# A change to a kernel

A Trainium2 kernel in raw Bass. Each change is traced through the code before it is run; then its result is given, and at the end why.

## The inputs

From the reference program:

~~~python
D_MODEL = 1024
BATCH = 1
SEQ = 256
DEPTH = 1
MIX_WIDTH = D_MODEL
POOL_WIDTH = MIX_WIDTH // 2
POOL_WINDOWS = (2, 4, 8, 16)
N_POOL_GROUPS = len(POOL_WINDOWS)
POOL_GROUP_DIM = POOL_WIDTH // N_POOL_GROUPS
ATTN_WIDTH = MIX_WIDTH - POOL_WIDTH
HEAD_DIM = 64
N_ATTN_HEADS = ATTN_WIDTH // HEAD_DIM
DILATED_BRANCHES = ((128, 1), (512, 4), (2048, 16))
ATTN_BLOCK = 128
IN_WIDTH = POOL_WIDTH + 3 * ATTN_WIDTH
N_REL_BUCKETS = 32
REL_MAX_EXACT = N_REL_BUCKETS // 2
REL_MAX_DISTANCE = 2048
N_EXPERTS = 32
TOP_K = 4
D_EXPERT = D_MODEL
SWIGLU_LIMIT = 7.0
SWIGLU_ALPHA = 1.702
MOE_BLOCK = 128
PLE_DIM = 256
NORM_EPS = 1e-6
NEG_INF = -1e30
DEPTH_2 = 2
EPS = 1e-6
ROPE_THETA = 10000.0
NEG_INF_2 = -1e30
D_FF = 2816
N_BRANCH = 3
MIX_WIDTH_2 = 512
MLA_HEADS = 8
MLA_Q_RANK = 256
MLA_KV_RANK = 128
MLA_NOPE = 64
MLA_ROPE = 32
MLA_V = 64
MLA_QK = MLA_NOPE + MLA_ROPE
ATTN_BLOCK_Q = 128
GDN_HEADS = 4
GDN_DK = 128
GDN_DV = 128
GDN_CONV = 4
GDN_CHUNK = 64
MOBA_HEADS = 8
def setup_inputs(seed=0):
    out = dict(first_inputs(seed))
    for name, value in second_inputs(seed + 1).items():
        if name != "x":
            out[name + "_2"] = value
    return out
def setup_inputs(seed=0):
    import zlib
    import numpy as np
    out = dict(_drawn_inputs(seed))
    spreads = {}
    factors = {'b_gate_up': 8.0,
     'b_down': 8.0,
     'g_ple': 5.631,
     'ffa_norm_2': 4.241,
     'mix_norm_2': 3.331,
     'mla_cq_norm_2': 8.0,
     'mla_ckv_norm_2': 8.0,
     'mla_q_norm_2': 8.0,
     'mla_k_norm_2': 8.0,
     'gdn_out_norm_2': 7.176,
     'moba_q_norm_2': 8.0,
     'moba_k_norm_2': 8.0,
     'ffb_norm_2': 5.158}
    for name, (base, spread) in spreads.items():
        noise = np.random.default_rng([zlib.crc32(name.encode()), seed]).standard_normal(out[name].shape)
        drawn = base * np.exp(spread * noise) if base else spread * noise
        out[name] = jnp.asarray(drawn.astype(out[name].dtype))
    for name, factor in factors.items():
        out[name] = (out[name] * factor).astype(out[name].dtype)
    return out
~~~

## The kernel

This version passes the check below. Parts that the changes do not touch are left out, as marked.

~~~python
import concourse.bass as bass
from concourse import mybir
from concourse.alu_op_type import AluOpType as ALU
from contextlib import ExitStack, contextmanager
from itertools import chain
import numpy as np
F32 = mybir.dt.float32
I32 = mybir.dt.int32
F32R = mybir.dt.float32r
ACT = mybir.ActivationFunctionType
AX = mybir.AxisListType
P = 128
S, D = 256, 1024
NT, KC = S // P, D // P
EPS = 1e-6
NEG = -1e30
H, V = 8, 64
# ... lines 18 to 21 left out
SLOTS, EXTRA_SLOTS = 6, 2
# ... lines 23 to 48 left out
MLA_D, MOBA_D, FIRST_D = 96, 64, 64
GH = 4
def columns(widths):
    at, out = 0, {}
    for name, w in widths:
        out[name] = (at, at + w)
# ... lines 55 to 61 stand in the diff
LVEC = columns([("conv", 48), ("c_norm", 3), ("q_norm", 96), ("k_norm", 96), ("qn_col", 1), ("kn_col", 1), ("out_norm", P),
                ("moba_q", 64), ("moba_k", 64), ("a_log", GH), ("dt", GH)])
POOL_WORDS = 4 * NT * S
SILU_TMP, ZEROS, STATS, SCRATCH = 2048, 17700, 18804, 19172
RAW_SLOTS, SPLIT_SLOTS = 4, 3
LAYER_COUNT = {
# ... lines 68 to 76 left out
        self.count, self.at = list(start), {}
    def add(self, key, bank):
        self.at[key] = (bank, self.count[bank])
        self.count[bank] += 1
class Core:
    def __init__(self, nc, ctx):
# ... lines 83 to 86 left out
        self.const = sb("const", [P, CONST["all"][1]])
# ... lines 88 to 95 left out
        self.bank = [ctx.enter_context(nc.psum_tensor(f"bank{b}", [P, 512], F32)) for b in range(8)]
# ... lines 97 to 120 left out
    def c(self, name, w=None):
        a, b = CONST[name]
        return self.const[:, a:b]
# ... lines 124 to 127 left out
        at = FVEC["all"][1] - 3 * KC + (0, None, KC)[n]
        return self.fvec[:, at:at + KC]
    def final_columns(self):
        at = FVEC["all"][1] - KC
# ... lines 132 to 135 left out
    def s(self, at, *shape):
        n = int(np.prod(shape))
        v = self.scratch[:, at:at + n]
        if len(shape) == 1:
            return v
        names = "abcd"[:len(shape)]
        return v.rearrange(f"p ({' '.join(names)}) -> p {' '.join(names)}", **dict(zip(names, shape)))
# ... lines 143 to 146 left out
        self.part, self.uses = part, self.parts[part]
# ... lines 148 to 162 left out
        before = self.part * LAYER_COUNT[name] if self.part in range(LAYERS) else 0
# ... lines 164 to 166 left out
    def claim(self, pe, key):
        b, k = self.uses.at[key]
        assert self.claimed[b] == k, key
        self.claimed[b] += 1
        if k:
            pe.wait_ge(self.bank_free[b], k)
        return self.bank[b], self.bank_full[b]
# ... lines 174 to 182 left out
    def filled(self, eng, key):
        b, k = self.uses.at[key]
        eng.wait_ge(self.bank_full[b], k + 1)
        return self.bank[b], self.bank_free[b]
    def evacuated(self, eng, *keys):
        for key in keys:
            b, k = self.uses.at[key]
            eng.wait_ge(self.bank_free[b], k + 1)
def part(bank, *shape):
    n = int(np.prod(shape))
    names = "abc"[:len(shape)]
    return bank[:, 0:n].rearrange(f"p ({' '.join(names)}) -> p {' '.join(names)}", **dict(zip(names, shape)))
# ... lines 195 to 207 left out
def bc(ap, shape):
    return ap.to_broadcast(shape)
# ... lines 210 to 220 left out
def norm_dve(k, dve, link, n, gain, power=0):
# ... lines 222 to 226 left out
    for half in range(2):
        for t in range(NT):
            b, free = k.filled(dve, ("norm", n, t, half))
            nc.vector.tensor_tensor(k.hT[:, 4 * half:4 * half + 4, t * P:(t + 1) * P], part(b, 4, P),
                                    bc(gain[:, 4 * half:4 * half + 4].unsqueeze(2), [P, 4, P]), ALU.mult).then_inc(free, 1)
# ... lines 232 to 240 left out
                last = nc.tensor.transpose(b[:, j * P:(j + 1) * P], k.h[:, t, c * P:(c + 1) * P], k.c("ident"))
# ... lines 242 to 247 left out
        self.qk, self.ident = k.s(qk, 2 * NT * H, d), k.c("ident")
# ... lines 249 to 261 left out
    rows = slice(h % 2 * V, (h % 2 + 1) * V)
# ... lines 263 to 266 left out
        row = (q * NT + t) * H + 2 * pair
        both = a.qk[:, row:row + 2, :].rearrange("p h d -> p (h d)")
        last = nc.tensor.transpose(b[:, pair * P:(pair + 1) * P], both, a.ident)
# ... lines 270 to 273 left out
        b, full = k.claim(pe, ("qkT", 0, q, t))
# ... lines 275 to 285 left out
    per = 4 if t == 0 else 2
    for g in range(H // per):
        b, full = k.claim(pe, ("pT", 0, t, g))
# ... lines 289 to 293 left out
                last = k.nc.tensor.transpose(b[:, at:at + P], a.prob[t][:, h, c * P:(c + 1) * P], k.c("ident"))
# ... lines 295 to 298 left out
    b, full = k.claim(pe, ("oT", 0, t))
# ... lines 300 to 306 left out
def qk_turned_act(k, act, a, q):
    for t in range(NT):
        b, free = k.filled(act, ("qkT", 0, q, t))
        k.nc.scalar.copy(a.qkT[:, q, :, t * P:(t + 1) * P], part(b, 4, P)).then_inc(free, 1)
# ... lines 311 to 316 left out
    per = 4 if t == 0 else 2
    for g in range(H // per):
        b, free = k.filled(act, ("pT", 0, t, g))
        k.nc.scalar.copy(a.pT[t][:, attn_probs_heads(t, g), :, :].rearrange("p a b c -> p a (b c)"),
                         part(b, per, (t + 1) * P)).then_inc(free, 1)
def attn_scores_dve(k, dve, a, t, scale, mask):
    V_ = k.nc.vector
    for g in range(4):
        b, free = k.filled(dve, ("score", 0, t, g))
        heads_of = twin_heads(g)
        s = a.prob[t][:, heads_of, :]
        V_.scalar_tensor_tensor(out=s, in0=part(b, 2, 2 * P)[:, :, 0:(t + 1) * P], scalar=scale, in1=mask(t, heads_of),
                                op0=ALU.mult, op1=ALU.add).then_inc(free, 1)
        k.evacuated(dve, ("score", 0, t, g))
        V_.tensor_reduce(a.st[:, 8 * t:8 * t + 8][:, heads_of], s, AX.X, ALU.max, negate=True).then_inc(k.sem("max_ready"), 1)
def attn_normalise_dve(k, dve, link, a, t):
    V_ = k.nc.vector
# ... lines 334 to 341 left out
def attn_values_act(k, act, a, t):
    b, _free = k.filled(act, ("oT", 0, t))
    k.nc.scalar.copy(a.outT[0][:, :, t * P:(t + 1) * P], part(b, 4, P)).then_inc(k.sem("outT_hi"), 1)
def attn_values_dve(k, dve, a, t):
    b, free = k.filled(dve, ("oT", 0, t))
    hi, lo = (v[:, :, t * P:(t + 1) * P] for v in a.outT)
    dve.wait_ge(*k.at("outT_hi", t + 1))
    k.nc.vector.tensor_tensor(lo, part(b, 4, P), hi, ALU.subtract).then_inc(free, 1)
def first_raw(k, n):
    half, c = divmod(n, 4)
    at = half % 2 * HALF + c * 512
# ... lines 353 to 387 left out
def turned_hi_act(k, act, t, half):
    b, _free = k.filled(act, ("norm", 0, t, half))
    k.nc.scalar.copy(k.turned[0][:, 4 * half:4 * half + 4, t * P:(t + 1) * P], part(b, 4, P)).then_inc(k.sem("turned_hi"), 1)
def turned_lo_dve(k, dve, t, half):
    b, free = k.filled(dve, ("norm", 0, t, half))
    hi, lo = (v[:, 4 * half:4 * half + 4, t * P:(t + 1) * P] for v in k.turned)
    dve.wait_ge(*k.at("turned_hi", 2 * t + half + 1))
    k.nc.vector.tensor_tensor(lo, part(b, 4, P), hi, ALU.subtract).then_inc(free, 1)
def rows_pe(k, pe, key, w, lhsT, cols, chunks=KC):
    for t in range(NT):
        b, full = k.claim(pe, key + (t,))
# ... lines 399 to 405 left out
class Splits:
    def __init__(self, k, eng):
        self.k, self.eng, self.done = k, eng, 0
    def to(self, end):
# ... lines 410 to 438 left out
    layer, at = divmod(i, len(HALVES))
# ... lines 440 to 448 left out
def hi_act(k, act, i):
    if i >= SPLIT_SLOTS:
        act.wait_ge(*half_read(k, i - SPLIT_SLOTS))
    for n, at in pieces(i):
        act.wait_ge(k.later_arrived[n % RAW_SLOTS], 16 * (n // RAW_SLOTS + 1 + 2 * FIRST_UNITS // RAW_SLOTS))
        k.nc.scalar.copy(k.w[0][i % SPLIT_SLOTS][:, at], k.raw[n % RAW_SLOTS][:, 0:at.stop - at.start]).then_inc(k.shared("weights_hi"), 1)
def lo_pool(k, pool, i):
    for n, at in pieces(i):
        pool.wait_ge(k.shared("weights_hi"), n + 1)
        k.nc.gpsimd.tensor_tensor(k.w[1][i % SPLIT_SLOTS][:, at], k.raw[n % RAW_SLOTS][:, 0:at.stop - at.start],
                                  k.w[0][i % SPLIT_SLOTS][:, at], ALU.subtract).then_inc(k.shared("weights_split"), 1)
# ... lines 460 to 471 left out
        b, full = k.claim(pe, key)
# ... lines 473 to 505 left out
    st, at = k.s(STATS, 8), columns_half(half)
# ... lines 507 to 513 left out
def lnorm_hi(k, act, n, t, half):
# ... lines 515 to 517 left out
    k.nc.scalar.copy(k.hT2[0][:, 4 * half:4 * half + 4, t * P:(t + 1) * P], part(b, 4, P)).then_inc(k.sem("hT_hi"), 1)
def lnorm_variance(k, dve, link, n, t):
    V_, st = k.nc.vector, k.s(STATS, 8)
# ... lines 521 to 523 left out
    link(V_.scalar_tensor_tensor(out=first, in0=second, scalar=1.0 / D, in1=first, op0=ALU.mult, op1=ALU.add))
    V_.reciprocal(first, first).then_inc(k.sem("variance_inverse"), 1)
def lnorm_h(k, dve, n, t, half):
    v, at = k.s(STATS, 8)[:, 2 * t:2 * t + 1], columns_half(half)
# ... lines 528 to 540 left out
        last = k.nc.vector.tensor_scalar(k.s(RSTD_DIAG, NT, P)[:, t, :], k.c("ident"), scales[t], None, ALU.mult)
    last.then_inc(k.sem("diag_ready"), 1)
def rstd_pe(k, pe, n):
    b, full = k.claim(pe, ("rstd", n))
    pe.wait_ge(*k.at("diag_ready", n + 1))
    for t in range(NT):
        last = k.nc.tensor.matmul(b[:, t * P:(t + 1) * P], k.c("ones"), k.s(RSTD_DIAG, NT, P)[:, t, :], start=(t == 0), stop=(t == NT - 1))
    last.then_inc(full, 1)
def lnorm_lo(k, dve, n, t, half):
    b, free = k.filled(dve, ("norm", n, t, half))
# ... lines 551 to 553 left out
    k.nc.vector.tensor_tensor(lo, part(b, 4, P), hi, ALU.subtract).then_inc(free, 1)
# ... lines 555 to 564 left out
    before, written = (k.part - 1, ("ffn_out", 1, t, half)) if k.part else ("ple", ("proj", half, t))
# ... lines 566 to 568 left out
    rows = k.h if n == 1 else k.x
# ... lines 570 to 574 left out
        b, full = k.claim(pe, ("norm", n, t, half))
        for j in range(4):
            c = 4 * half + j
            last = k.nc.tensor.transpose(b[:, j * P:(j + 1) * P], rows[:, t, c * P:(c + 1) * P], k.c("ident"))
# ... lines 579 to 656 left out
    for g, (b, full) in enumerate(banks):
# ... lines 658 to 692 left out
        for at, (t, v) in enumerate(HI_ORDER if between is None else LATE_ORDER):
# ... lines 694 to 716 left out
def ffn_act(k, act, n, splits, between=()):
    silu = k.s(SILU_TMP, 2, S)
    splits.to(half_at(k, (f"ffn{n}", "in", 0, 0)) + SPLIT_SLOTS)
    for kind, u in FFN_STEPS:
# ... lines 721 to 730 left out
        for j in range(2):
# ... lines 732 to 737 left out
            k.nc.scalar.copy(k.act2[0][:, 2 * u % 12 + j, :], ffn_bank(k, n, u, j)[:, 0:S]).then_inc(k.sem("act_hi"), 1)
# ... lines 739 to 745 left out
def ffn_dve(k, dve, link, n):
    V_ = k.nc.vector
    silu, rstd = k.s(SILU_TMP, 2, S), k.s(RSTD_ROWS, S)
    b, free = k.filled(dve, ("rstd", n))
    V_.tensor_copy(rstd, b[:, 0:S]).then_inc(free, 1)
    k.evacuated(dve, ("rstd", n))
    for kind, u in FFN_STEPS:
        if kind == "out":
            continue
        for j in range(2):
# ... lines 756 to 769 left out
            V_.tensor_tensor(lo, gate[:, 0:S], hi, ALU.subtract).then_inc(free, 1)
def ffn_out_dve(k, dve, n, t, v):
    b, free = k.filled(dve, ("ffn_out", n, t, v))
    x = k.x[:, t, v * 512:(v + 1) * 512]
    k.nc.vector.scalar_tensor_tensor(out=x, in0=b[:, :], scalar=0.5, in1=x, op0=ALU.mult, op1=ALU.add).then_inc(free, 1)
A_QK, B_T, C_V, D_QK, E_V, F_GDN, G_CONV, T_SMALL = 0, 3072, 7168, 8192, 11264, 12288, 15360, 18432
GAIN, RSTD_ROWS, RSTD_DIAG, JUNK = E_V, 2560, 2816, D_QK
LEVELS = 7
# ... lines 778 to 780 left out
        at = (A_QK, D_QK)[n]
        self.qk, self.ident = k.s(at, 2 * NT * H, self.d), k.c("ident")
# ... lines 783 to 798 left out
    V_ = k.nc.gpsimd
# ... lines 800 to 813 left out
    V_, (r0, r1) = k.nc.vector, a.groups[g]
# ... lines 815 to 820 left out
    V_, (r0, r1) = k.nc.vector, a.groups[g]
# ... lines 822 to 825 left out
    b, full, _free = k.borrow(dve, ("rope", a.n, 0))
# ... lines 827 to 831 left out
    V_, (r0, r1) = k.nc.vector, a.groups[g]
# ... lines 833 to 836 left out
    rows = a.qk.rearrange("p (r h) d -> p r h d", h=H)[:, r0:r1]
# ... lines 838 to 845 left out
    last = V_.tensor_tensor(x2, x2, c2, ALU.mult)
# ... lines 847 to 862 left out
def moba_act(k, act, a, i):
    for t in range(NT):
        b, free = k.filled(act, ("moba", i, t))
        to = a.v[:, t] if i == 2 else a.qk[:, (i * NT + t) * H:(i * NT + t + 1) * H, :]
        k.nc.scalar.copy(to, part(b, H, 64)).then_inc(free, 1)
# ... lines 868 to 872 left out
def transposed_pe(k, pe, a):
    for q, t in QKT:
        if t == 0 and q == len(a.groups) - 1:
            k.evacuated(pe, ("rope", a.n, 1))
        elif t == 0 and q == 0:
# ... lines 878 to 882 left out
        for half in range(2):
            b, full = k.claim(pe, ("qkT", a.n, q, t, half))
            for j in range(4):
                row = (q * NT + t) * H + 4 * half + j
                last = k.nc.tensor.transpose(b[0:a.d, j * P:(j + 1) * P], a.qk[:, row, :], k.c("ident"))
# ... lines 888 to 890 left out
def transposed_act(k, act, a):
    act.wait_ge(*k.at("q_scale", 1))
    for q, t in QKT:
        if a.n == 1:
            b, free = k.filled(act, ("qkT", a.n, q, t))
            k.nc.scalar.copy(a.qkT[:, q, :, t * P:(t + 1) * P], part(b, 4, P)).then_inc(free, 1)
            continue
        for half in range(2):
            b, free = k.filled(act, ("qkT", a.n, q, t, half))
            to = a.qkT[0:a.d, q, 4 * half:4 * half + 4, t * P:(t + 1) * P]
            if a.n == 0 and q == 0:
                k.nc.scalar.activation(to, part(b, 4, P)[0:a.d], ACT.Identity, scale=k.s(T_SMALL, 1)[0:a.d]).then_inc(free, 1)
            else:
                k.nc.scalar.copy(to, part(b, 4, P)[0:a.d]).then_inc(free, 1)
def score_keys(a, t):
    return [("score", a.n, t, g) for g in range((2, 4)[t])]
def heads_of_bank(a, t, g):
    per = (4, 2)[t]
    if a.n == 0:
        return slice(per * g, per * g + per)
    return twin_heads(g) if t else slice(g, H, 2)
# ... lines 912 to 916 left out
        w, per = (t + 1) * P, (4, 2)[t]
# ... lines 918 to 938 left out
def scores_dve(k, dve, a, t, g):
    V_, w, per = k.nc.vector, (t + 1) * P, (4, 2)[t]
    b, free = k.filled(dve, ("score", a.n, t, g))
    heads_of = heads_of_bank(a, t, g)
    s = a.prob[t][:, heads_of, :]
    mask = bc(k.c("causal")[:, (1 - t) * P:2 * P].unsqueeze(1), [P, per, w])
    V_.scalar_tensor_tensor(out=s, in0=part(b, per, w), scalar=a.d ** -0.5, in1=mask, op0=ALU.mult, op1=ALU.add).then_inc(free, 1)
    k.evacuated(dve, ("score", a.n, t, g))
    V_.tensor_reduce(a.st[:, 8 * t:8 * t + 8][:, heads_of], s, AX.X, ALU.max, negate=True).then_inc(k.sem("max_ready"), 1)
# ... lines 948 to 953 left out
def normalise_dve(k, dve, link, a, t, g):
    V_, w, per = k.nc.vector, (t + 1) * P, (4, 2)[t]
# ... lines 956 to 960 left out
    V_.tensor_tensor(s, s, bc(inverse.unsqueeze(2), [P, per, w]), ALU.mult)\
# ... lines 962 to 971 left out
def probs_pe(k, pe, a, t):
    per = (4, 2)[t]
    for g in range(H // per):
        b, full = k.claim(pe, ("pT", a.n, t, g))
        pe.wait_ge(*k.at("probs_normalised", 6 * a.n + 2 * t + g + 1))
        for j, h in enumerate(range(H)[heads_of_bank(a, t, g)]):
            for c in range(t + 1):
                at = (j * (t + 1) + c) * P
                last = k.nc.tensor.transpose(b[:, at:at + P], a.prob[t][:, h, c * P:(c + 1) * P], k.c("ident"))
        last.then_inc(full, 1)
def probs_transposed_act(k, act, a, t):
    per = (4, 2)[t]
    for g in range(H // per):
        b, free = k.filled(act, ("pT", a.n, t, g))
        k.nc.scalar.copy(a.pT[t][:, heads_of_bank(a, t, g), :, :].rearrange("p a b c -> p a (b c)"),
                         part(b, per, (t + 1) * P)).then_inc(free, 1)
def values_pe(k, pe, a):
    for t in range(NT):
        b, full = k.claim(pe, ("oT", a.n, t))
        k.evacuated(pe, *[("pT", a.n, t, g) for g in range((2, 4)[t])])
        for pair in range(H // 2):
            for c in range(t + 1):
                for g in range(2):
                    last = k.nc.tensor.matmul(b[g * V:(g + 1) * V, pair * P:(pair + 1) * P], a.v[:, c, 2 * pair + g, :],
                                              a.pT[t][:, 2 * pair + g, c, :], start=(c == 0), stop=(c == t))
        last.then_inc(full, 1)
def values_dve(k, dve, link, a):
    for t in range(NT):
        b, free = k.filled(dve, ("oT", a.n, t))
        hi, lo = (v[:, :, t * P:(t + 1) * P] for v in a.outT)
        link(k.nc.vector.tensor_copy(hi, part(b, 4, P)))
        k.nc.vector.tensor_tensor(lo, part(b, 4, P), hi, ALU.subtract).then_inc(free, 1)
class Gdn:
    def __init__(self, k):
        self.cv = k.s(G_CONV, 12, S)
        self.decay, self.m, self.qk = (k.s(F_GDN + 1024 * i, NT, GH, P) for i in range(3))
        self.gdiag = k.s(F_GDN + 1024, NT, GH, P)
        self.sq, self.ss_rows = k.s(F_GDN + 1024, 8, S), k.s(F_GDN + 2048, 2 * S)
# ... lines 1010 to 1015 stand in the diff
        self.vn, self.osq = k.s(D_QK, NT, GH, P), k.s(A_QK + 2048, NT, GH, P)
        self.z = k.h[:, 0, :].rearrange("p (t n) -> p t n", t=NT)
        self.o = k.h[:, 1, :].rearrange("p (t h n) -> p t h n", t=NT, h=GH)
        small = lambda at, *shape: k.s(STATS + 208 + at, *shape)
        self.beta, self.xa, self.nax, self.ex, self.ln = (small(8 * i, NT, GH) for i in range(5))
        self.eal, self.g, self.gsum, self.glast = small(40, GH), small(44, NT, GH), small(52, NT, GH), small(60, GH)
        self.gsum_all, self.eg, self.dk, self.ostat = small(52, 12), small(64, NT, GH), small(72, GH), small(76, NT, GH)
        self.inv, self.rs = small(84, NT, 8), small(100, NT, 8)
        self.beta2, self.klen, self.egk, self.ovar = (small(116 + 8 * i, NT, GH) for i in range(4))
        self.ab = k.s(T_SMALL + 16, NT, 2 * GH)
        self.b_in, self.a_in = self.ab[:, :, 0:GH], self.ab[:, :, GH:2 * GH]
def heads_mm(nc, b, lhsT, rhs):
    for h in range(GH):
# ... lines 1029 to 1039 stand in the diff
    G, conv = Gdn(k), k.lv("conv").rearrange("p (c j) -> p c j", j=4)
    b, _free = k.filled(act, ("raw", i, pair))
    for j in range(2):
        c = 4 * i + 2 * pair + j
        last = k.nc.scalar.activation(G.cv[:, c, :], b[:, j * S:(j + 1) * S], ACT.Identity, scale=conv[:, c, 3:4])
    last.then_inc(k.sem("conv_begun"), 1)
CONV_ORDER = ((1, 0), (1, 1), (0, 0), (0, 1), (2, 0), (2, 1))
def conv_dve(k, dve, link, i, pair):
    G, conv = Gdn(k), k.lv("conv").rearrange("p (c j) -> p c j", j=4)
    b, free = k.filled(dve, ("raw", i, pair))
# ... lines 1050 to 1062 left out
    G = Gdn(k)
# ... lines 1064 to 1067 left out
    G, nc = Gdn(k), k.nc
# ... lines 1069 to 1071 left out
    nc.scalar.activation(G.beta, G.b_in, ACT.Tanh, scale=0.5)
    act.wait_ge(*k.at("ex_ready", 1))
    nc.scalar.activation(G.ln, G.ex, ACT.Ln, bias=1.0).then_inc(k.sem("softplus"), 1)
def gate_logits_dve(k, dve, link):
    G, V_ = Gdn(k), k.nc.vector
# ... lines 1077 to 1079 left out
    link(V_.scalar_tensor_tensor(out=G.xa, in0=G.xa, scalar=0.0, in1=G.ln, op0=ALU.max, op1=ALU.add))
    V_.tensor_tensor(G.g, G.xa, bc(G.eal.unsqueeze(1), [P, NT, GH]), ALU.mult).then_inc(k.sem("g_ready"), 1)
    dve.wait_ge(*k.at("g_ready", 1))
    for t in range(NT):
        ins = V_.tensor_tensor(G.gdiag[:, t], same(k, "tri"), heads(G.g[:, t, :]), ALU.mult)
    ins.then_inc(k.sem("gdiag_ready"), 1)
def heads(ap):
    return bc(ap.unsqueeze(2), [P, GH, P])
def same(k, name):
    return bc(k.c(name).unsqueeze(1), [P, GH, P])
def decay_pe(k, pe):
    G, nc = Gdn(k), k.nc
    b, full = k.claim(pe, ("gc",))
    pe.wait_ge(*k.at("g_ready", 1))
    nc.tensor.matmul(b[:, 0:4], k.c("tri"), G.g[:, 0, :], start=True, stop=True)
    nc.tensor.matmul(b[:, 4:8], k.c("tri"), G.g[:, 1, :], start=True, stop=True)
    nc.tensor.matmul(b[:, 8:12], k.c("ones"), G.g[:, 0, :], start=True, stop=True).then_inc(full, 1)
    pe.wait_ge(*k.at("gdiag_ready", 1))
    for t in range(NT):
        b, full = k.claim(pe, ("gcB", t))
        nc.tensor.matmul(b[:, :], k.c("ones"), G.gdiag[:, t, :, :], start=True, stop=True).then_inc(full, 1)
def decay_dve(k, dve):
    G, V_ = Gdn(k), k.nc.vector
    b, free = k.filled(dve, ("gc",))
    V_.tensor_copy(G.gsum_all, b[:, 0:12]).then_inc(free, 1)
    k.evacuated(dve, ("gc",))
    V_.tensor_tensor(G.dk, G.glast, G.gsum[:, 0, :], ALU.subtract).then_inc(k.sem("dk_in"), 1)
    for t in range(NT):
        b, free = k.filled(dve, ("gcB", t))
        V_.tensor_tensor(G.decay[:, t], part(b, GH, P), same(k, "after_mask"), ALU.add).then_inc(free, 1)
    for t in range(NT):
        k.evacuated(dve, ("gcB", t))
        V_.tensor_tensor(G.decay[:, t], G.decay[:, t], heads(G.gsum[:, t, :]), ALU.subtract).then_inc(k.sem("decay_in"), 1)
def decay_act(k, act):
    G, nc = Gdn(k), k.nc
# ... lines 1115 to 1121 left out
    G, nc = Gdn(k), k.nc
# ... lines 1123 to 1125 left out
def lengths_pe(k, pe):
    G, nc = Gdn(k), k.nc
    b, full = k.claim(pe, ("ss",))
    pe.wait_ge(*k.at("sq_ready", 2))
    for i in range(2):
        for h in range(GH):
            last = nc.tensor.matmul(b[h * 32:(h + 1) * 32, i * S:(i + 1) * S], k.c("ones")[:, 0:32], G.sq[:, 4 * i + h, :],
                                    start=True, stop=True)
    last.then_inc(full, 1)
def lengths_copied_act(k, act):
    b, free = k.filled(act, ("ss",))
    k.nc.scalar.copy(Gdn(k).ss_rows, b[:, :]).then_inc(free, 1)
def lengths_turned_pe(k, pe):
    G, nc = Gdn(k), k.nc
    b, full = k.claim(pe, ("ssT",))
    k.evacuated(pe, ("ss",))
    for t in range(NT):
        for i in range(2):
            at = i * S + t * P
            last = nc.tensor.transpose(b[:, (2 * t + i) * P:(2 * t + i + 1) * P], G.ss_rows[:, at:at + P], k.c("ident"))
    last.then_inc(full, 1)
def lengths_dve(k, dve, link):
    G, V_ = Gdn(k), k.nc.vector
    b, free = k.filled(dve, ("ssT",))
# ... lines 1150 to 1159 left out
    G = Gdn(k)
    act.wait_ge(*k.at("l2_inverse", 1))
    k.nc.scalar.activation(G.rs, G.inv, ACT.Sqrt).then_inc(k.sem("l2_rstd"), 1)
def products_pe(k, pe, name):
    G, nc = Gdn(k), k.nc
    k_ready = {"KK": 2, "QK": 2}[name]
    pe.wait_ge(*k.at("conv_silu", k_ready))
    for t in range(NT):
        b, full = k.claim(pe, (name, t))
        cols = slice(t * P, (t + 1) * P)
        keys = G.cv[:, GH:2 * GH, cols]
        heads_mm(nc, b, keys, keys if name == "KK" else G.cv[:, 0:GH, cols]).then_inc(full, 1)
def turned_pe(k, pe):
    G, nc = Gdn(k), k.nc
    pe.wait_ge(*k.at("conv_silu", 3))
    for key, c0, t in ((("vT", 0), 8, 0), (("vT", 1), 8, 1), (("kdec",), GH, 0)):
        b, full = k.claim(pe, key)
        for h in range(GH):
            last = nc.tensor.transpose(b[:, h * P:(h + 1) * P], G.cv[:, c0 + h, t * P:(t + 1) * P], k.c("ident"))
        last.then_inc(full, 1)
def turned_act(k, act):
    G, nc = Gdn(k), k.nc
    for t in range(NT):
        b, free = k.filled(act, ("vT", t))
        nc.scalar.copy(G.v[:, t], part(b, GH, P)).then_inc(free, 1)
def turned_dve(k, dve):
    G = Gdn(k)
    dve.wait_ge(*k.at("eg_ready", 1))
    b, free = k.filled(dve, ("kdec",))
    k.nc.vector.tensor_tensor(G.kdec, part(b, GH, P), heads(G.dk), ALU.mult).then_inc(free, 1)
def inner_dve(k, dve, link):
    G, V_ = Gdn(k), k.nc.vector
    for t in range(NT):
        b, free = k.filled(dve, ("KK", t))
        V_.tensor_tensor(G.m[:, t], part(b, GH, P), G.m[:, t], ALU.mult).then_inc(free, 1)
    for t in range(NT):
        b, free = k.filled(dve, ("QK", t))
        V_.tensor_tensor(G.qk[:, t], part(b, GH, P), G.decay[:, t], ALU.mult).then_inc(free, 1)
def lower_dve(k, dve, link):
    G, V_ = Gdn(k), k.nc.vector
    first = k.c("levels")[:, 0:V]
    for rows in HALF_ROWS:
        k.evacuated(dve, ("QK", 0), ("QK", 1))
        ins = V_.tensor_tensor(G.XT[rows], G.m[rows, :, :, rows],
                               bc(first[rows].unsqueeze(1).unsqueeze(1), [V, NT, GH, V]), ALU.mult)
    link(ins)
    ident = bc(k.c("ident_halves").unsqueeze(1), [P, GH, V])
    for t in range(NT):
# ... lines 1208 to 1238 stand in the diff
    for t in range(NT):
# ... lines 1240 to 1246 stand in the diff
        k.evacuated(pe, ("P", LEVELS - 1, t), ("PX", LEVELS - 2, t))
        b, full = k.claim(pe, ("PX", LEVELS - 1, t))
        for h in range(GH):
            last = nc.tensor.matmul(b[top, h * V:(h + 1) * V], G.P[bottom, t, h, :], G.whole_XT[bottom, t, h, bottom],
                                    start=True, stop=True)
        last.then_inc(full, 1)
def whole_zeros_dve(k, dve):
    k.nc.vector.memset(Gdn(k).whole_XT[V:P, :, :, 0:V], 0.0)
def level_dve(k, dve, lev):
    G, V_ = Gdn(k), k.nc.vector
    mask = bc(k.c("levels")[:, lev * V:(lev + 1) * V].unsqueeze(1), [P, GH, V])
    for t in range(NT):
        b, free = k.filled(dve, ("P", lev, t))
        if lev > 1:
            k.evacuated(dve, ("XP", lev - 1, t))
# ... lines 1262 to 1268 stand in the diff
            continue
        for rows in HALF_ROWS:
            ins = V_.tensor_tensor(G.whole_XT[rows, t, :, rows], G.XT[rows, t], part(b, GH, V)[rows], ALU.subtract)
        ins.then_inc(free, 1)
def last_level_dve(k, dve):
    G, V_, (top, bottom) = Gdn(k), k.nc.vector, HALF_ROWS
    for t in range(NT):
        b, free = k.filled(dve, ("P", LEVELS - 1, t))
        V_.tensor_copy(G.P[bottom, t], part(b, GH, V)[bottom]).then_inc(free, 1)
    for t in range(NT):
        b, free = k.filled(dve, ("PX", LEVELS - 1, t))
        V_.tensor_scalar(G.whole_XT[top, t, :, bottom], part(b, GH, V)[top], -1.0, None, ALU.mult).then_inc(free, 1)
def tail_pe(k, pe, fill):
    G, nc = Gdn(k), k.nc
    fill(1)
    b, full = k.claim(pe, ("vn", 0))
    pe.wait_ge(*k.at("r_ready", 1))
    k.evacuated(pe, ("PX", LEVELS - 1, 0))
# ... lines 1287 to 1289 left out
    b, full = k.claim(pe, ("S1",))
    heads_mm(nc, b, G.kdec, G.vn[:, 0]).then_inc(full, 1)
    b, full = k.claim(pe, ("go", 0))
# ... lines 1293 to 1295 left out
    b, full = k.claim(pe, ("KS",))
    heads_mm(nc, b, G.cv[:, GH:2 * GH, P:2 * P], G.S1).then_inc(full, 1)
    b, full = k.claim(pe, ("QS",))
    heads_mm(nc, b, G.cv[:, 0:GH, P:2 * P], G.S1).then_inc(full, 1)
    fill(2)
    b, full = k.claim(pe, ("vn", 1))
    pe.wait_ge(*k.at("r_ready", 2))
    k.evacuated(pe, ("PX", LEVELS - 1, 1))
# ... lines 1304 to 1306 left out
    b, full = k.claim(pe, ("go", 1))
# ... lines 1308 to 1315 left out
def tail_steps_dve(k, dve, link):
# ... lines 1317 to 1326 left out
    link(V_.tensor_tensor(G.tmp, G.v[:, 1], G.tmp, ALU.subtract))
# ... lines 1328 to 1337 left out
def z_gain_dve(k, dve):
    k.evacuated(dve, ("z", 0), ("z", 1))
    z8 = k.h[:, 0, :].rearrange("p (a n) -> p a n", n=P)
    k.nc.vector.tensor_tensor(z8, z8, bc(k.lv("out_norm").unsqueeze(1), [P, 8, P]), ALU.mult).then_inc(k.sem("z_ready"), 1)
def out_norm_dve(k, dve, link, t):
# ... lines 1343 to 1346 left out
    link(V_.tensor_reduce(st, G.osq[:, t], AX.X, ALU.add))
# ... lines 1348 to 1360 left out
def out_turned_pe(k, pe, t):
# ... lines 1362 to 1364 left out
    for h in range(GH):
        last = nc.tensor.transpose(b[:, h * P:(h + 1) * P], G.o[:, t, h, :], k.c("ident"))
    last.then_inc(full, 1)
def out_turned_act(k, act, t):
    b, _free = k.filled(act, ("goT", t))
    k.nc.scalar.copy(k.act2[0][:, 4:8, t * P:(t + 1) * P], part(b, 4, P)).then_inc(k.sem("go_hi"), 1)
def out_turned_dve(k, dve, t):
# ... lines 1372 to 1374 left out
    k.nc.vector.tensor_tensor(lo, part(b, 4, P), hi, ALU.subtract).then_inc(free, 1)
GATE_AT = {0: A_QK, 2: B_T, 1: B_T + 2048}
def gates_pe(k, pe, n, v):
    banks = {}
    for h in range(2):
        w = weights_pe(k, pe, ("gates", n, v, h), 512)
        for t in range(NT):
# ... lines 1382 to 1391 left out
            elif t == 1:
# ... lines 1393 to 1408 left out
def branch_dve(k, dve, link, n, dp):
# ... lines 1410 to 1413 left out
    to = g if n == 0 else b[:, :]
# ... lines 1415 to 1434 left out
def comb_dve(k, dve, dp):
# ... lines 1436 to 1438 left out
    k.nc.vector.scalar_tensor_tensor(out=lo, in0=part(b, 4, P), scalar=0.5, in1=hi, op0=ALU.mult, op1=ALU.subtract).then_inc(free, 1)
# ... lines 1440 to 1504 left out
def first_part(k, dram, block):
# ... lines 1506 to 1515 left out
    def _(sp):
# ... lines 1517 to 1546 left out
        sp.dma_start(dram["rev"], bc(rev[0:H, :].unsqueeze(1), [H, COPIES, DIST])).then_inc(k.sem("rev_stored"), 16)
# ... lines 1548 to 1651 left out
    def _(act):
# ... lines 1653 to 1664 left out
        def rows(i, t):
            b, free = k.filled(act, ("rows", i, t))
            to = (a.qk[:, t * H:(t + 1) * H, :], a.qk[:, (NT + t) * H:(NT + t + 1) * H, :], a.v[:, t, :, :], u_rows[:, t])[i]
            nc.scalar.activation(to, part(b, *((4, P) if i == 3 else (H, 64))), ACT.Identity, scale=rstd[:, t:t + 1]).then_inc(free, 1)
# ... lines 1669 to 1692 left out
    def _(dve):
# ... lines 1694 to 1724 left out
        for g in range(4):
            b, free = k.filled(dve, ("mixed", g))
            dve.wait_ge(*k.at("mixed_hi", g + 1))
            nc.vector.scalar_tensor_tensor(out=k.turned[1][:, g, :], in0=b[:, 0:S], scalar=k.f("pool_scale")[:, g:g + 1],
                                           in1=k.turned[0][:, g, :], op0=ALU.mult, op1=ALU.subtract).then_inc(free, 1)
# ... lines 1730 to 1791 left out
def experts_part(k, dram, block):
# ... lines 1793 to 1820 left out
    def _(sp):
# ... lines 1822 to 1825 left out
        def load(group, m):
# ... lines 1827 to 1835 left out
            to = k.ring[slot] if slot >= SLOTS else k.ring[slot][:, :]
            sp.dma_start(to, dram["expert_units"][bass.ds(nxt, 1)].rearrange("o p n -> (o p) n")).then_inc(k.arrived[slot], 16)
# ... lines 1838 to 2004 left out
    def _(act):
# ... lines 2006 to 2026 left out
        nc.scalar.copy(gselT, part(k.bank[TURN_KEYS["selT",]], NT, P)).then_inc(free_of["selT",], 1)
        groups_n = groups_of(act)
        with act.Fori(0, groups_n) as group:
            for turn in range(GROUP):
                it = group * GROUP + turn
                for half in range(2):
                    b, free = turn_filled(act, ("rows", half), it)
                    nc.scalar.copy(rows[:, half, :], b[:, :]).then_inc(free, 1)
# ... lines 2035 to 2038 left out
                nc.scalar.copy(gselT, part(b, NT, P)).then_inc(free, 1)
                b, free = turn_filled(act, ("y",), it)
                nc.scalar.copy(y, b[:, :]).then_inc(free, 1)
    @block.vector
    def _(dve):
# ... lines 2044 to 2052 left out
        def hT_of(t, half):
            b, free = k.filled(dve, ("norm", 0, t, half))
            V_.tensor_tensor(k.hT[:, 4 * half:4 * half + 4, t * P:(t + 1) * P], part(b, 4, P),
                             bc(gain[:, 4 * half:4 * half + 4].unsqueeze(2), [P, 4, P]), ALU.mult).then_inc(free, 1)
# ... lines 2057 to 2109 left out
        top = best[:, :, 0]
        V_.tensor_tensor(ex, logits, wide(top), ALU.subtract).then_inc(k.sem("centred"), 1)
# ... lines 2112 to 2120 left out
        V_.tensor_reduce(count, b[:, 0:E], AX.X, ALU.max).then_inc(free, 1)
# ... lines 2122 to 2130 left out
        def take(half, b, free):
            V_.tensor_tensor(xsel[:, 4 * half:4 * half + 4, :], part(b, 4, P)[:, :, 0:SL],
                             bc(gain[:, 4 * half:4 * half + 4].unsqueeze(2), [P, 4, SL]), ALU.mult).then_inc(free, 1)
# ... lines 2134 to 2243 left out
def ple_act(k, act, splits):
# ... lines 2245 to 2255 left out
    splits.to(SPLIT_SLOTS - 1)
# ... lines 2257 to 2260 left out
    splits.to(SPLIT_SLOTS)
# ... lines 2262 to 2303 left out
def ple_dve(k, dve, link):
    V_, st, gain = k.nc.vector, k.s(STATS, 8), k.f("g_ple")
    for t in range(NT):
# ... lines 2307 to 2312 left out
        for half in range(2):
            b, free = k.filled(dve, ("norm", 0, t, half))
            V_.tensor_tensor(k.s(PLE_HT, KC, S)[:, 4 * half:4 * half + 4, t * P:(t + 1) * P], part(b, 4, P),
                             bc(gain[:, 4 * half:4 * half + 4].unsqueeze(2), [P, 4, P]), ALU.mult).then_inc(free, 1)
# ... lines 2317 to 2346 left out
def layer_uses(start, unit_banks, out_banks):
# ... lines 2348 to 2351 left out
    def add(*pairs):
        for key, bank in pairs:
            uses.add(key, bank)
# ... lines 2355 to 2361 left out
    add(*[(("qkT", 0) + key[1:], b) for key, b in zip(turned, (1, 3, 4, 5, 1, 3, 4, 5))])
# ... lines 2363 to 2369 left out
    add(*[(("qkT", 1, q, t), b) for (q, t), b in zip(QKT, (7, 6, 3, 4))])
    add((("KK", 0), 5), (("KK", 1), 2), (("QK", 0), 3), (("QK", 1), 4))
    add((("score", 1, 0, 0), 5), (("score", 1, 0, 1), 2))
    add(*[(("score", 1, 1, g), b) for g, b in enumerate((6, 7, 3, 4))])
    add((("vT", 0), 1), (("vT", 1), 0), (("kdec",), 5))
    add((("gates", 0, 0), 2), (("gates", 0, 1), 1))
# ... lines 2376 to 2382 stand in the diff
        add(*[(("P", lev, t), 4 * t + 3) for t in range(NT)])
        for t in range(NT):
            if lev < LEVELS - 1:
                add((("XP", lev, t), 4 * t + 1))
            add((("PX", lev, t), 4 * t + 2))
    add((("gates", 2, 0), 0), (("gates", 2, 1), 4))
# ... lines 2389 to 2423 left out
def layer_pe(k, pe, next_norm):
# ... lines 2425 to 2460 left out
    for t in range(NT):
        b, full = k.claim(pe, ("cT", t))
        for c in range(3):
            last = nc.tensor.transpose(b[:, c * P:(c + 1) * P], cn[:, t, c * P:(c + 1) * P], k.c("ident"))
# ... lines 2465 to 2518 left out
    for lev in range(1, LEVELS - 1):
        level_pe(k, pe, lev, fill)
# ... lines 2521 to 2541 left out
def layer_act(k, act, splits, x_ready, x_final):
# ... lines 2543 to 2570 left out
    for t in range(NT):
        for i in range(2):
            b, free = k.filled(act, ("q", t, i))
            nc.scalar.copy(mla.qk[:, t * H + 4 * i:t * H + 4 * i + 4, :], part(b, 4, MLA_D)).then_inc(free, 1)
    splits.past(("up", 0))
    for t in range(NT):
        for i in range(2):
# ... lines 2578 to 2580 left out
            nc.scalar.copy(mla.v[:, t, 4 * i:4 * i + 4, :], part(b, 4, P)[:, :, 64:P]).then_inc(free, 1)
# ... lines 2582 to 2675 left out
def layer_dve(k, dve, link, x_pieces):
# ... lines 2677 to 2703 left out
    for t, (b, free) in enumerate(mla_bank):
        r = (NT + t) * H
        V_.tensor_copy(mla.qk[:, r:r + H, 64:96], bc(b[:, 384:416].unsqueeze(1), [P, H, 32])).then_inc(free, 1)
    conv_dve(k, dve, link, 1, 0)
    gain_c = k.lv("c_norm")
    for t in range(NT):
        b, free = k.filled(dve, ("cT", t))
        cols = slice(t * P, (t + 1) * P)
        link(V_.tensor_tensor(cT[0][:, :, cols], part(b, 3, P), bc(gain_c.unsqueeze(2), [P, 3, P]), ALU.mult))
        for c in range(3):
            ins = V_.scalar_tensor_tensor(out=cT[1][:, c, cols], in0=b[:, c * P:(c + 1) * P], scalar=gain_c[:, c:c + 1],
                                          in1=cT[0][:, c, cols], op0=ALU.mult, op1=ALU.subtract)
# ... lines 2716 to 2746 left out
    for lev in range(1, LEVELS - 1):
        level_dve(k, dve, lev)
# ... lines 2749 to 2846 left out
def constants():
    p, n = np.arange(P)[:, None], np.arange(P)[None, :]
    c = {"ident": p == n, "flip": p + n == P - 1, "ones": np.ones((P, P)), "tri": n >= p, "tri_strict": n > p,
         "after_mask": np.where(n >= p, 0.0, NEG), "iota": n + 0 * p, "slot": n % SL + 0 * p,
         "causal": np.where(np.arange(2 * P)[None, :] <= p + P, 0.0, NEG)}
    levels = []
    for lev in range(LEVELS - 1):
        b = 1 << lev
        level = (n // (2 * b) == p // (2 * b)) & (n % (2 * b) >= b) & (p % (2 * b) < b)
        level = level.T if lev else level
# ... lines 2857 to 2862 stand in the diff
        for name, f in (("cos", np.cos), ("sin", np.sin)):
            c[f"{name}{half}"] = f(ang.astype(np.float64)).reshape(NT, P, half).transpose(1, 0, 2).reshape(P, NT * half)
    const = np.zeros((P, CONST["all"][1]), np.float32)
    for name, a in c.items():
        const[:, CONST[name][0]:CONST[name][1]] = a
    t = np.arange(S)
# ... lines 2869 to 2890 left out
def layer_parts(i, l):
# ... lines 2892 to 2906 left out
    for n, name in enumerate(("ffa", "ffb")):
        both = ffn_parts(i[f"{name}_w_in_2"][l], i[f"{name}_w_out_2"][l])
        for kind, units in zip(("in", "out"), both):
# ... lines 2910 to 2923 left out
def nope_column(v):
    return np.concatenate([v[:64], np.ones(P - 64, np.float32)])[:, None]
# ... lines 2926 to 2977 left out
~~~

## The check

Each version is built for the chip and then run in the instruction-level simulator with its race detector on. The run must end, and the outputs must be finite and agree with the reference within bounds. A version can fail by a data race, a semaphore race, a deadlock, NaN or inf, wrong values, a read of memory that it has not written, or a refusal by the build. The simulator fills memory that was never written with NaN and refuses most reads of bytes that still belong to an earlier tile.

## Change 1, to the kernel above

~~~diff
--- before.py
+++ after.py
@@ -55,7 +55,7 @@
         at += w
     out["all"] = (0, at)
     return out
-CONST = columns([("ident", P), ("ones", P), ("tri", P), ("after_mask", P), ("causal", 2 * P), ("levels", 6 * V), ("ident_halves", V), ("cos16", 32),
+CONST = columns([("ident", P), ("ones", P), ("tri", P), ("after_mask", P), ("causal", 2 * P), ("levels", 6 * V), ("ident_halves", V), ("minus_halves", V), ("cos16", 32),
                  ("sin16", 32), ("cos32", 64), ("sin32", 64), ("flip", P), ("tri_strict", P), ("iota", P), ("slot", P)])
 FVEC = columns([("g_mix", KC), ("g_ffn", KC), ("g_ple", KC), ("pool_scale", 4), ("b_router", E), ("w_router", KC * E), ("w_beyond", P - E)])
 GAINS = FVEC["b_router"][0]
@@ -1010,6 +1010,7 @@
         self.XT, self.X = k.s(F_GDN, NT, GH, V), k.s(D_QK, NT, GH, V)
         self.P = k.s(A_QK + 2048, NT, GH, V)
         self.whole_XT = k.s(E_V, NT, GH, P)
+        self.m_other, self.X_last = k.s(F_GDN + 512, NT, GH, V), k.s(D_QK + 512, NT, GH, V)
         self.v = k.s(C_V, NT, GH, P)
         self.kdec = k.s(G_CONV + 2048, GH, P)
         self.R, self.S1, self.tmp = k.s(D_QK + 1024, NT, GH, P), k.s(D_QK + 2048, GH, P), k.s(D_QK + 2560, GH, P)
@@ -1029,11 +1030,9 @@
         last = nc.tensor.matmul(b[:, h * P:(h + 1) * P], lhsT[:, h, :], rhs[:, h, :], start=True, stop=True)
     return last
 HALF_ROWS = (slice(0, V), slice(V, P))
-def blocks_mm(nc, b, lhsT, rhs):
-    for h in range(GH):
-        for rows in HALF_ROWS:
-            last = nc.tensor.matmul(b[rows, h * V:(h + 1) * V], lhsT(rows, h), rhs[rows, h, :], start=True, stop=True)
-    return last
+OTHER = (slice(V, P), slice(0, V))
+def block_mm(nc, b, to, h, lhsT, rhs, start=True, stop=True):
+    return nc.tensor.matmul(b[to, h * V:(h + 1) * V], lhsT, rhs, start=start, stop=stop)
 def raw_pe(k, pe, i, pair):
     return columns_pe(k, pe, ("gdn", i, pair), [("raw", i, pair)], k.hT2, KC)
 def tap_act(k, act, i, pair):
@@ -1208,31 +1207,58 @@
         V_.tensor_tensor(G.XT[:, t], ident, G.XT[:, t], ALU.subtract).then_inc(k.sem("xt_ready"), 1)
 def first_level_pe(k, pe):
     G, nc = Gdn(k), k.nc
-    ident = bc(k.c("ident_halves").unsqueeze(1), [P, GH, V])
+    ident = k.c("ident_halves")
     for t in range(NT):
         b, full = k.claim(pe, ("X", t))
         pe.wait_ge(*k.at("xt_ready", t + 1))
-        blocks_mm(nc, b, lambda rows, h: G.XT[rows, t, h, :], ident).then_inc(full, 1)
+        for h in range(GH):
+            for rows, other in zip(HALF_ROWS, OTHER):
+                last = block_mm(nc, b, other, h, G.XT[rows, t, h, :], ident[rows])
+        last.then_inc(full, 1)
+    for t in range(NT):
+        b, full = k.claim(pe, ("mS", t))
+        for h in range(GH):
+            for rows, other in zip(HALF_ROWS, OTHER):
+                last = block_mm(nc, b, other, h, ident[rows], G.m[rows, t, h, rows])
+        last.then_inc(full, 1)
 def first_level_act(k, act):
     G = Gdn(k)
     for t in range(NT):
         b, free = k.filled(act, ("X", t))
         k.nc.scalar.copy(G.X[:, t], part(b, GH, V)).then_inc(free, 1)
+    for t in range(NT):
+        b, free = k.filled(act, ("mS", t))
+        k.nc.scalar.copy(G.m_other[:, t], part(b, GH, V)).then_inc(free, 1)
 def level_pe(k, pe, lev, fill):
     G, nc = Gdn(k), k.nc
     for t in range(NT):
         b, full = k.claim(pe, ("P", lev, t))
-        k.evacuated(pe, ("X", t) if lev == 1 else ("XP", lev - 1, t))
-        blocks_mm(nc, b, lambda rows, h: G.m[rows, t, h, rows], G.X[:, t]).then_inc(full, 1)
+        if lev == 1:
+            k.evacuated(pe, ("X", t), ("mS", t))
+        else:
+            k.evacuated(pe, ("XP", lev - 1, t))
+        for h in range(GH):
+            for rows, other in zip(HALF_ROWS, OTHER):
+                last = block_mm(nc, b, rows, h, G.m_other[other, t, h, :], G.X[other, t, h, :])
+        last.then_inc(full, 1)
     fill(1)
+    minus = k.c("minus_halves")
     for t in range(NT):
         k.evacuated(pe, ("P", lev, t))
         if lev > 1:
             k.evacuated(pe, ("PX", lev - 1, t))
-        b, full = k.claim(pe, ("XP", lev, t))
-        blocks_mm(nc, b, lambda rows, h: G.XT[rows, t, h, :], G.P[:, t]).then_inc(full, 1)
-        b, full = k.claim(pe, ("PX", lev, t))
-        blocks_mm(nc, b, lambda rows, h: G.P[rows, t, h, :], G.XT[:, t]).then_inc(full, 1)
+        xp, xp_full = k.claim(pe, ("XP", lev, t))
+        px, px_full = k.claim(pe, ("PX", lev, t))
+        for h in range(GH):
+            for rows, other in zip(HALF_ROWS, OTHER):
+                if lev < LEVELS - 2:
+                    last_xp = block_mm(nc, xp, other, h, G.XT[rows, t, h, :], G.P[rows, t, h, :])
+                elif rows == HALF_ROWS[0]:
+                    block_mm(nc, xp, rows, h, G.XT[rows, t, h, :], G.P[rows, t, h, :], stop=False)
+                    last_xp = block_mm(nc, xp, rows, h, minus[other], G.X[other, t, h, :], start=False)
+                last_px = block_mm(nc, px, rows, h, G.P[rows, t, h, :], G.XT[rows, t, h, :])
+        last_xp.then_inc(xp_full, 1)
+        last_px.then_inc(px_full, 1)
 def last_level_pe(k, pe, fill):
     G, nc, (top, bottom) = Gdn(k), k.nc, HALF_ROWS
     fill(1)
@@ -1240,7 +1266,7 @@
         b, full = k.claim(pe, ("P", LEVELS - 1, t))
         k.evacuated(pe, ("XP", LEVELS - 2, t))
         for h in range(GH):
-            last = nc.tensor.matmul(b[bottom, h * V:(h + 1) * V], G.m[top, t, h, bottom], G.X[top, t, h, :], start=True, stop=True)
+            last = nc.tensor.matmul(b[bottom, h * V:(h + 1) * V], G.m[top, t, h, bottom], G.X_last[top, t, h, :], start=True, stop=True)
         last.then_inc(full, 1)
     fill(1)
     for t in range(NT):
@@ -1262,7 +1288,11 @@
         V_.tensor_tensor(G.P[:, t], part(b, GH, V), mask, ALU.mult).then_inc(free, 1)
     for t in range(NT):
         b, free = k.filled(dve, ("XP", lev, t))
-        V_.tensor_tensor(G.X[:, t], G.X[:, t], part(b, GH, V), ALU.subtract).then_inc(free, 1)
+        if lev < LEVELS - 2:
+            V_.tensor_tensor(G.X[:, t], G.X[:, t], part(b, GH, V), ALU.subtract).then_inc(free, 1)
+        else:
+            top = HALF_ROWS[0]
+            V_.tensor_scalar(G.X_last[top, t], part(b, GH, V)[top], -1.0, None, ALU.mult).then_inc(free, 1)
         b, free = k.filled(dve, ("PX", lev, t))
         if lev < LEVELS - 2:
             V_.tensor_tensor(G.XT[:, t], G.XT[:, t], part(b, GH, V), ALU.subtract).then_inc(free, 1)
@@ -2376,7 +2406,7 @@
     add((("pT", 1, 0, 0), 6), (("pT", 1, 0, 1), 1))
     add((("gates", 0, 2), 0))
     add(*[(("pT", 1, 1, g), b) for g, b in enumerate((7, 3, 4, 6))])
-    add((("X", 0), 2), (("X", 1), 1))
+    add((("X", 0), 2), (("X", 1), 1), (("mS", 0), 6), (("mS", 1), 4))
     add((("gates", 0, 3), 5), (("oT", 1, 0), 3), (("oT", 1, 1), 7))
     add(*[(("branch", 0, dp), b) for dp, b in enumerate((0, 4, 0, 4))])
     for lev in range(1, LEVELS):
@@ -2857,6 +2887,7 @@
         levels.append(np.concatenate([level[0:V, 0:V], level[V:P, V:P]], axis=0))
     c["levels"] = np.concatenate(levels, axis=1)
     c["ident_halves"] = p % V == n[:, 0:V]
+    c["minus_halves"] = -1.0 * c["ident_halves"]
     for half in (16, 32):
         freq = np.float32(10000.0) ** (-np.arange(half, dtype=np.float32) * np.float32(2.0) / np.float32(2 * half))
         ang = np.arange(S, dtype=np.float32)[:, None] * freq[None, :].astype(np.float32)
~~~

### Trace

1. The hunks in order.
- `CONST`: new column `minus_halves`, 64 words; later columns shift.
- `Gdn`: `m_other` at `F_GDN + 512`, `X_last` at `D_QK + 512`, each 2·4·64 = 512 words.
- `blocks_mm` becomes `block_mm` with output rows `to`; `OTHER` is the swapped halves.
- `first_level_pe`: `X` written to the other half; new key `("mS", t)`.
- `first_level_act`: copies `mS` into `m_other`.
- `level_pe`: `P` from `m_other` and `X`; `XP` and `PX` interleaved; at lev 5 a two-matmul group.
- `last_level_pe`: reads `X_last`.
- `level_dve`: at lev 5 writes `X_last`.
- `layer_uses`: `mS` on banks 6 and 4.
- `constants`: `minus_halves = -ident_halves`.

2. Constants. Every printed use goes by name through `CONST[name]`, and `constants()` fills the new column. The growth is 256 bytes per partition; the total cannot be formed from the printed lines.

3. Addresses. `XT` is words 12288–12799 and `m_other` 12800–13311; `m` starts at `F_GDN + 1024` = 13312. `decay` covers 12288–13311, so does `m_other` overwrite live `decay`? Its printed last readers are the `QK` products of `inner_dve`, which increment `free`. `lower_dve` waits `k.evacuated(dve, ("QK", 0), ("QK", 1))` before `xt_ready`; PE waits `xt_ready` before the `X` matmuls, the `mS` matmuls follow them, and ACT writes `m_other` only after `filled(act, ("mS", t))`. That chain orders the write. `X` is 8192–8703, `X_last` 8704–9215, `R` starts at 9216, so none overlap. `vn` covers 8192–9215; its writer is in lines left out, behind the `("vn", t)` matmul, which waits `evacuated(pe, ("PX", 6, t))`, after the `P` 6 matmuls that read `X_last`.

4. Is `m` complete for `mS`? `mS` t reads `G.m[rows, t, h, rows]` after both `xt_ready` waits. `lower_dve` reads both tiles of `m` after the `QK` wait and before `xt_ready`, and the `KK` products precede those in the DVE queue, which the Trainium skill's "PSUM — Partial Sum Buffer" gives as strict FIFO. PE's wait on `xt_ready` covers it.

5. Values of the first level. `block_mm(b, other, h, XT[rows], ident[rows])` gives `XT[rows]ᵀ` on the other half: X_top on partitions 64–127, X_bottom on 0–63. `mS` gives `m[rows, rows]` on the other half likewise. Both halves and all 256 columns are written, matching `part(b, GH, V)`. Operands of each matmul share a start partition, and outputs start at 0 or 64; `last_level_pe` already has top inputs with bottom outputs.

6. Levels 1 to 4. `P[rows] = m_other[other]ᵀ · X[other]` equals the old `m[rows, rows]ᵀ · X[rows]`, in normal layout. `XP` lands on `other`, which fits the swapped `X` in `G.X - part(b)`. `PX` stays on `rows`, fitting `XT`. The algebra is unchanged, and `m_other` is read only after `evacuated(pe, ("X", t), ("mS", t))`.

7. Level 5, accumulation. For top rows, `XT[top]ᵀ P[top]` with `start=True, stop=False` writes columns h·64 to h·64+63 of bank 4t+1, partitions 0–63; then `minus[64:128]ᵀ · X[64:128]` with `start=False` adds −X_top. Does another `first_mm` intervene? The next start in that bank is head h+1, after the pair closes, and it clears bits, not data. DVE's −1 factor gives X_top − XP, the old value. `X` at lev 5 was written by the `("XP", 4, t)` evacuation, which the `P` 5 step awaited. The flags are sound.

8. Level 5, row tiles in one bank. Where do the two matmuls sit in the array? By the Trainium skill's "TensorE: Matmul & The Clock Gate", the row tile is the start partition of `lhsT` and `rhs`, and matmuls in distinct row groups run concurrently, a few nanoseconds apart. The first has operands at partition 0, the second at partition 64. Both write `xp[0:64, h*64:(h+1)*64]`: the same bank, quadrants 0 and 1, the same bytes. Between the two lines there is no wait, and the first carries no `then_inc`. Matmuls complete in program order, but that orders only their ends. The Trainium skill's "PSUM — Partial Sum Buffer" states that different row tiles cannot access one bank together, that software must synchronise them, and that two such writes in one bank and quadrant raise `PSUM_COLLISION`. Each is 64 columns wide. This is an unordered bank conflict for h = 0 to 3, t = 0 and 1, in every layer, first at lev 5, t = 0, h = 0, bank 1.

9. Do other steps mix row tiles in one bank and quadrant? In `X` (banks 2, 1) and `mS` (6, 4), row tile 0 writes partitions 64–127 and row tile 64 writes 0–63: different quadrants. `P` (banks 3, 7) is the same with halves exchanged. At levels 1 to 4, `XP` and `PX` are banks 1/2 and 5/6, and within each bank a row tile keeps its own quadrants. Across keys, `claim` waits on `bank_free`. Only step 8 has the conflict.

10. Claim order. Bank 6 now runs `pT 1 1 3`, `mS 0`, `PX 1 1`; bank 4 runs `pT 1 1 2`, `mS 1`, `branch 0 1`. `mS` directly follows `X` on PE and in the list, where it stands before `("gates", 0, 3)`, so `self.claimed[b] == k` holds wherever the `X` position was true. On ACT the `mS` copies follow the `X` copies and need only the `pT` evacuations by ACT; the call order in `layer_act` is left out.

11. Both claims before the matmuls. PE now waits for the `PX` bank before any `XP` matmul. For lev > 1 that is `("PX", lev - 1, t)`, awaited two lines above. For lev 1, bank 2 last held `("X", 0)` and bank 6 `("mS", 1 - 1)`, i.e. `mS 0`; both were awaited at the `P` 1, t = 0 step. No cycle forms. Each of `xp_full` and `px_full` gets one increment; at lev 5 `last_xp` is set on the top trip, on the accumulating matmul of h = 3.

12. DVE at lev 5. It reads only `[top]`, which is written; the bottom half of the bank is not read. The operand is one PSUM fp32 input with an SBUF output, both from partition 0. `last_level_pe` reads `X_last[top, t]` after `evacuated(pe, ("XP", 5, t))`. Earlier readers of 8704–9215 include the PE transposes of the second attention's `qk` at `D_QK`, claimed before `KK`, so earlier in the PE queue.

13. Weighing. Addresses, values, claims and semaphore counts close in steps 2–7 and 9–12. One fault stands: the pair of matmuls from row tiles 0 and 64 into the same bank and quadrants at lev 5, with nothing between them, on every schedule. The printed lines do not show whether the build or the race detector reports it, or whether the simulator checks row tiles at all; in kind it is a PSUM bank conflict. The forecast is a data race at the `minus[other]` matmul.

Verdict before the run: it fails with a data race (chance of passing: 42 in 100).

### Result

The version failed with a data race.

~~~text
PsumBankConflict: PSUM bank conflict (core 0): PE WRITE(bank1) and the earlier PE WRITE(bank1) both use PSUM bank 1, partitions 0-31, and nothing orders them: the earlier instruction is PE instruction #5223 and engine PE is only synchronized with PE instructions through #5208. PSUM collision: two Tensor Engine matmuls from different row tiles (stationary operands at SBUF partitions 0 and 64, tiling mode 64x64) write the same PSUM bank quadrant (partitions 0-63 and 0-63) without ordering. The PE array runs different row tiles of one tiling mode concurrently; on trn2 this is NRT error 1004 (PSUM_COLLISION) at 4 or more fp32 columns per matmul and silently wrong sums at 1-2 columns.
Prior Instruction I-6731 :  PE Matmult wait:S[bank_free2]>=34 out=[dt.float32@bank1_set:[[512, 64], [1, 64]]] in=[dt.float32@scratch_set+2048:[[19172, 64], [1, 64]], dt.float32@scratch_set+12288:[[19172, 64], [1, 64]]] start_tensor_calc=True stop_tensor_calc=False tile_size=(64, 64) tile_position=(0, 0) 
Current Instruction I-6732 :  PE Matmult out=[dt.float32@bank1_set:[[512, 64], [1, 64]]] in=[dt.float32@scratch_set+1235200:[[19172, 64], [1, 64]], dt.float32@const_set+128192:[[1984, 64], [1, 64]]] start_tensor_calc=False stop_tensor_calc=True tile_size=(64, 64) tile_position=(64, 0) 
~~~

## Trying a fix

Step 8 found it: #5223 and the instruction after it are `XT`·`P` (row tile 0) and `minus[other]`·`X` (row tile 64), unordered in bank1. A repair by ordering has to cover that pair, and each later head's row-tile-0 matmul after the row-tile-64 write before it.

~~~diff
--- before.py
+++ after.py
@@ -1232,4 +1232,5 @@
 def level_pe(k, pe, lev, fill):
     G, nc = Gdn(k), k.nc
+    minus, (top, bottom), early = k.c("minus_halves"), HALF_ROWS, []
     for t in range(NT):
         b, full = k.claim(pe, ("P", lev, t))
@@ -1238,4 +1239,8 @@
         else:
             k.evacuated(pe, ("XP", lev - 1, t))
+        if lev == LEVELS - 2:
+            xp, xp_full = k.claim(pe, ("XP", lev, t))
+            nc.tensor.matmul(xp[top, 0:GH * V], minus[bottom], G.X[bottom, t], start=True, stop=False)
+            early.append((xp, xp_full))
         for h in range(GH):
             for rows, other in zip(HALF_ROWS, OTHER):
@@ -1243,10 +1248,9 @@
         last.then_inc(full, 1)
     fill(1)
-    minus = k.c("minus_halves")
     for t in range(NT):
         k.evacuated(pe, ("P", lev, t))
         if lev > 1:
             k.evacuated(pe, ("PX", lev - 1, t))
-        xp, xp_full = k.claim(pe, ("XP", lev, t))
+        xp, xp_full = early[t] if early else k.claim(pe, ("XP", lev, t))
         px, px_full = k.claim(pe, ("PX", lev, t))
         for h in range(GH):
@@ -1255,6 +1259,5 @@
                     last_xp = block_mm(nc, xp, other, h, G.XT[rows, t, h, :], G.P[rows, t, h, :])
                 elif rows == HALF_ROWS[0]:
-                    block_mm(nc, xp, rows, h, G.XT[rows, t, h, :], G.P[rows, t, h, :], stop=False)
-                    last_xp = block_mm(nc, xp, rows, h, minus[other], G.X[other, t, h, :], start=False)
+                    last_xp = block_mm(nc, xp, rows, h, G.XT[rows, t, h, :], G.P[rows, t, h, :], start=False, stop=(h == GH - 1))
                 last_px = block_mm(nc, px, rows, h, G.P[rows, t, h, :], G.XT[rows, t, h, :])
         last_xp.then_inc(xp_full, 1)
~~~

One 256-column minus matmul per tile now precedes `P` 5. That product's completion, DVE's evacuation and PE's wait order it before every `XP` matmul. Its single start clears the bits once, so all heads accumulate. The printed loop puts no other key on bank 4t+1 between, so claims should hold. Remaining risks are the simulator's treatment of a group left open across `fill(1)`, and a later fault that this one hid. Chance of passing: 84 in 100.

The patched version passed the check.

The run confirms that the patched version builds and meets every bound of the check; it was not run on a chip. The patch cures the fault: the `P` 5 completion, DVE's evacuation and PE's wait already stood, and now lie between the two row tiles' writes. The early `XP` claim awaits only what PE had just awaited. The change is kept; only its per-head interleaving of the minus products goes. No hunk was tested alone.

## Why change 1 failed

The rule that decides the case is in the Trainium skill's "PSUM — Partial Sum Buffer": TensorE matmuls from different row tiles of one tiling mode may not write one bank and quadrant without ordering, and software has to supply it. Before the change `blocks_mm` was safe because each row tile wrote only its own `b[rows]` partitions. By that page a chip would be harmed too, with error 1004 from 4 fp32 columns upward against 64 here; no chip run of this kernel is shown.

The trace in hindsight. Step 8 decided it, and the run named the same pair.

Step 11 holds: bank 2 last held `("X", 0)` and bank 6 `("mS", 0)`, and `k.evacuated(pe, ("X", t), ("mS", t))` awaits both at the `P` 1, t = 0 step. Step 9 is wrong in one phrase, that `P` is "the same with halves exchanged": in `P`, as in `X` and `mS`, row tile 0 writes partitions 64–127 and row tile 64 writes 0–63. Its conclusion, that only step 8 has the conflict, fits the passing run.

Step 7's flags were sound as values but gave no order between row tiles. The patched version still accumulates −X and XP in one bank, with one start over all four heads.

Step 13's doubt is settled: the simulator's detector checks row tiles and reported the pair at run time. Step 3 (the writer of `vn`) and step 10 (call order in `layer_act`) rested on left-out lines.

To carry over. When a change lets a matmul's output partitions differ from its operands' partitions, list for each PSUM bank and quadrant the operand start partitions of every matmul that writes there without a wait between. A pair of one tiling mode with 64-row operands from partitions 0 and 64 that writes one bank and quadrant with no wait or explicit drain between is a collision even in program order, accumulating or not; with a wait between that covers the earlier write, as in the patched version, it is sound.
